# A change to a kernel

A Trainium2 kernel in raw Bass. Each change is traced through the code before it is run; then its result is given, and at the end why.

## The inputs

From the reference program:

~~~python
D_MODEL = 1024
BATCH = 1
SEQ = 256
DEPTH = 1
MEM_LEN = 256
POOL_WINDOWS = (2, 4, 8, 16)
POOL_GROUPS = 4
POOL_GROUP_DIM = D_MODEL // 8
POOL_DIM = POOL_GROUPS * POOL_GROUP_DIM
MLA_HEADS = 8
QK_NOPE_DIM = 128
QK_ROPE_DIM = 64
V_HEAD_DIM = 128
Q_LORA_RANK = 384
KV_LORA_RANK = 256
MLA_V_DIM = MLA_HEADS * V_HEAD_DIM
ROPE_THETA = 10000.0
Q_BLOCK = 128
XATTN_HEADS = 4
XATTN_HEAD_DIM = 128
XATTN_DIM = XATTN_HEADS * XATTN_HEAD_DIM
N_BRANCHES = 3
IN_SPLIT_SIZES = (POOL_DIM, Q_LORA_RANK, KV_LORA_RANK, QK_ROPE_DIM, XATTN_DIM, N_BRANCHES * D_MODEL)
D_IN = sum(IN_SPLIT_SIZES)
N_GROUPS = 4
EXPERTS_PER_GROUP = 8
N_EXPERTS = N_GROUPS * EXPERTS_PER_GROUP
TOP_K = 2
D_EXPERT = D_MODEL // 4
MOE_BLOCK = 128
RMS_EPS = 1e-6
NEG_INF = -1e30
N_HEADS = 16
HEAD_DIM = D_MODEL // N_HEADS
N_MIXERS = 2
CHUNK = 64
LEFT_CHUNKS = 8
BAND = (LEFT_CHUNKS + 1) * CHUNK
REL_CLIP = 128
N_REL = (CHUNK - 1) + REL_CLIP + 1
N_A_LAYERS = (DEPTH + N_MIXERS - 1) // N_MIXERS
def setup_inputs(seed=0):
    out = dict(first_inputs(seed))
    for name, value in second_inputs(seed + 1).items():
        if name != "x":
            out[name + "_2"] = value
    return out
def setup_inputs(seed=0):
    import zlib
    import numpy as np
    out = dict(_drawn_inputs(seed))
    spreads = {}
    factors = {'gate_b': 3.337,
     'mem_norm_g': 2.777,
     'b_router_group': 8.0,
     'b_router_expert': 2.71,
     'g_post_mix_2': 3.501,
     'g_pre_ffn_2': 3.595,
     'g_post_ffn_2': 4.84}
    for name, (base, spread) in spreads.items():
        noise = np.random.default_rng([zlib.crc32(name.encode()), seed]).standard_normal(out[name].shape)
        drawn = base * np.exp(spread * noise) if base else spread * noise
        out[name] = __import__('jax').numpy.asarray(drawn.astype(out[name].dtype))
    for name, factor in factors.items():
        out[name] = (out[name] * factor).astype(out[name].dtype)
    return out
~~~

## The kernel

This version passes the check below. Parts that the changes do not touch are left out, as marked.

~~~python
from contextlib import ExitStack
import numpy as np
import concourse.bass as bass
from concourse import mybir
F = mybir.dt.float32
FR = mybir.dt.float32r
I32 = mybir.dt.int32
ALU = mybir.AluOpType
ACT = mybir.ActivationFunctionType
AX = mybir.AxisListType.X
P = 128
RAW = 8
DENSE = 5
EXT = 10
BIG = 4
PIECES = 4
AHEAD = 3
FILL_X = 2
# ... lines 19 to 25 stand in the diff
EPS = 1e-6
MAGIC = 12582912.0
ABSENT = 3.0e38
TAKEN = 2.0e38
PI_IN = 3.1415925
TWO_PI_1 = 6.28125
TWO_PI_2 = float(np.float32(2 * np.pi - 6.28125))
TWO_PI_3 = float(2 * np.pi - 6.28125 - float(np.float32(2 * np.pi - 6.28125)))
C_ID, C_TRI, C_ONE, C_MASK, C_IOTA, C_RANK, C_INVF, C_END = np.cumsum([0, 128, 128, 1, 256, 32, 4, 32]).tolist()
G_MIX, G_MEM, G_Q, G_KV, G_POOL, G_MIX2, G_FFN2, G_ROUTE, G_FIN, G_EXP, G_END = np.cumsum([0, 8, 8, 3, 2, 4, 8, 8, 8, 8, 8]).tolist()
# ... lines 36 to 60 left out
    def up(self, name, *key):
        if name not in self.sems:
            self.sems[name] = self.semaphore("p_" + name.replace(" ", "_"))
        n = self.count[name] = self.count.get(name, 0) + 1
        assert self.real or (name, key) not in self.value, (name, key)
        self.value[name, key] = n
        self.latest = (self.sems[name], n)
        return self.sems[name], 1
    def at(self, name, *key):
        return (self.sems[name], self.value[name, key]) if self.real else (None, 1)
    def own(self):
        return self.latest
class Counting:
    engine = None
# ... lines 75 to 81 left out
        self.unit, self.first, self.rows, self.k0, self.last = unit, first, rows, k0, last
class Weights:
# ... lines 84 to 86 left out
    def split(self, key, *srcs, k0=0, total=None):
        self.run.setdefault(key, [])
        self.total[key] = total or sum(s.shape[1] for s in srcs)
        for src in srcs:
            k, n = src.shape[1], int(np.prod(src.shape[2:]))
            per = max(1, 1024 // n)
            for a in range(0, k, per):
                rows = min(per, k - a)
                self.run[key].append(len(self.pieces))
                self.pieces.append(Piece(len(self.units), a, rows, k0, k0 + rows == self.total[key]))
                k0 += rows
            self.units.append((src, (k, n), True))
    def whole(self, key, src):
        self.raws[key], self.key[len(self.units)] = len(self.units), key
        self.units.append((src, tuple(src.shape[1:]), False))
    def plan(self):
        freed = [u for u in range(self.dense_end) if self.units[u][2]]
        self.slot, self.before, self.nth = [0] * self.dense_end, [None] * self.dense_end, []
# ... lines 105 to 130 left out
        for z, (src, _, _) in zip(self.slot, self.units):
# ... lines 132 to 134 left out
        for q, p in enumerate(self.pieces):
            self.final[p.unit] = q
def weights(w_in, w_uq, w_uk, w_uv, pool_w, w_mem_kv, w_br_pool, w_br_mla, w_br_mem, w_out, w_gate_e, w_up_e,
            w_down_e, w_qkv, w_o, w_gate, w_up, w_down, cst_pool):
    wt = Weights()
# ... lines 140 to 147 stand in the diff
    wt.split("pool", *rows4(w_in[0], 0, 512))
    uq = w_uq[0].rearrange("(k p) (h c) -> p k h c", p=P, h=8)
    wt.split("uqr", uq[:, :, :, 128:192])
    wt.whole("poolc", cst_pool.rearrange("p (k n) -> p k n", k=8))
    wt.whole("poolw", pool_w[0].rearrange("g c d -> c g d"))
    for a in range(2):
        wt.split(("uqn", a), uq[:, :, 4 * a:4 * a + 4, 0:128])
# ... lines 155 to 171 left out
    wt.dense_end, wt.dense_pieces = len(wt.units), len(wt.pieces)
# ... lines 173 to 176 left out
    wt.expert_end = len(wt.units)
# ... lines 178 to 191 left out
def whole(steps):
    for _ in steps:
        pass
def beside(main, fill, n):
    for _ in main:
        for _ in range(n):
            next(fill, None)
def build(nc, x, mem, positions, w_in, gate_b, w_uq, w_uk, w_uv, pool_w, w_mem_kv, w_br_pool, w_br_mla,
          w_br_mem, w_out, w_gate_e, w_up_e, w_down_e, w_qkv, w_o, w_gate, w_up, w_down,
          gvec, grow, w_route, b_route, rel_ext, cst, cst_pool, out, force_general=False):
# ... lines 202 to 206 left out
def program(nc, ctx, x, mem, positions, gate_b, gvec, grow, w_route, b_route, rel_ext, cst, out, wt,
            w_gate_e, w_up_e, w_down_e, force_general):
    def sb(name, shape, dt=F):
        return ctx.enter_context(nc.sbuf_tensor(name, shape, dt))
    def sem(name):
        return ctx.enter_context(nc.semaphore(name))
    points = Points(sem)
    up, at, own = points.up, points.at, points.own
    bank = [ctx.enter_context(nc.psum_tensor(f"ps{i}", [P, 512], F)) for i in range(8)]
    raw = sb("raw", [P, RAW, 2048])
    with ExitStack() as rounded:
        wh, wl, fra, frb = (rounded.enter_context(nc.sbuf_tensor(n, s, FR)) for n, s in (
            ("wh", [P, PIECES, 1024]), ("wl", [P, PIECES, 1024]), ("fra", [P, 8192]), ("frb", [P, 4096])))
    ext = sb("ext", [P, EXT, 2048])
    hT = [fra[:, a:a + 2048].rearrange("p (t n) -> p t n", t=8) for a in (0, 2048)]
    mT = [fra[:, a:a + 2048].rearrange("p (t n) -> p t n", t=8) for a in (4096, 6144)]
# ... lines 223 to 227 left out
    X = sb("X", [P, 2, 1024])
    H = sb("H", [P, 2, 1024])
    junk = sb("junk", [P, 1024])
    C = sb("C", [P, C_END])
    G = sb("G", [P, G_END])
    st = sb("st", [P, 96])
    big = sb("big", [P, 9984])
    S3 = sb("S3", [P, 3, 512])
    cs = sb("cs", [P, 2, 2, 32])
    posi = sb("posi", [P, 2], I32)
# ... lines 238 to 240 left out
    S = [S3[:, i, :] for i in range(3)]
    scr = S3[:, 0:2, :].rearrange("p a n -> p (a n)")
    PT = [junk[:, 0:512], junk[:, 512:1024]]
    PT4 = [big[:, 8192 + 384 * z:8576 + 384 * z] for z in range(4)]
    ident = C[:, C_ID:C_ID + P]
    half = st[:, 88:90]
    posf = st[:, 92:94]
    cosb, sinb = cs[:, 0, :, :], cs[:, 1, :, :]
    def rms(name):
        k = st[:, RMS[name]:RMS[name] + 8]
        return k[:, 0:4], k[:, 4:8]
# ... lines 252 to 256 left out
    xkT = big[:, 0:1024].rearrange("p (t n) -> p t n", t=4)
    xv = big[:, 1024:2048].rearrange("p (t n) -> p t n", t=2)
    xqT = big[:, 2048:3072].rearrange("p (t n) -> p t n", t=4)
    krT = [big[:, 4352 + 256 * a:4608 + 256 * a] for a in range(2)]
    qrT = big[:, 4864:5888].rearrange("p (t n) -> p t n", t=4)
    qnT = big[:, 5888:7936].rearrange("p (t n) -> p t n", t=8)
    knT = big[:, 7936:9984].rearrange("p (t n) -> p t n", t=8)
    vv = H
    lat = big[:, 5888:6656].rearrange("p (i n) -> p i n", i=2)
# ... lines 266 to 272 stand in the diff
    pT = gb[:, 0, :].rearrange("p (g n) -> p g n", g=4)
    gbt = [gb[:, 0, 0:512], gb[:, 0, 512:1024]]
    gts = [[gb[:, 1, 0:512], gb[:, 1, 512:1024]], [S[0], S[1]]]
    wr = junk[:, 512:800].rearrange("p (k n) -> p k n", k=8)
    brow = rt[:, 16:52]
    x1T = big[:, 512:2560].rearrange("p (t n) -> p t n", t=8)
# ... lines 279 to 298 left out
    tri, ones = C[:, C_TRI:C_TRI + P], C[:, C_ONE:C_ONE + 1].to_broadcast([P, P])
# ... lines 300 to 317 left out
    def piece_view(q):
        p = wt.pieces[q]
        return slot_view(p.unit)[:, p.first:p.first + p.rows, :]
    s_slot = [sem(f"s_slot{z}") for z in range(RAW + EXT + BIG + 1)]
    def landed(u):
        return s_slot[wt.slot[u]], wt.nth[u]
    def released(u):
        if wt.units[u][2]:
# ... lines 326 to 332 stand in the diff
    last = {key: run[-1] for key, run in wt.run.items()}
    LATE = wt.dense_pieces
    branches = [(br, c) for br in (0, 2, 1) for c in range(2)]
    f_go, f_w, f_t, f_h, f_g, f_s, f_a, f_y, f_end, f_done = (
        sem(n) for n in ("f_go", "f_w", "f_t", "f_h", "f_g", "f_s", "f_a", "f_y", "f_end", "f_done"))
    limit = -1 if force_general else CAP
    rr = rms("pre")[1][:, 2:4]
    krow = rt[:, 64:320]
    diag = rt[:, 320:576]
    turned_rows = [S[i].rearrange("p (k n) -> p k n", k=4) for i in range(2)]
# ... lines 343 to 350 stand in the diff
    def pooled(g):
        return at("taken", "poolc") if g == 3 else at("pooled", g)
    def mixed_at(h):
        return at("taken", "poolw") if h == 3 else at("mixed", h)
    def sync(e, real):
        def fetch(u):
            if wt.before[u] is not None:
                e.wait_ge(*released(wt.before[u]))
            src, dst = wt.units[u][0], slot_view(u)
            if len(src.shape) == 4:
                for a in range(src.shape[1]):
                    e.dma_start(dst[:, a, :].rearrange("p (b c) -> p b c", b=src.shape[2]), src[:, a]).then_inc(
                        s_slot[wt.slot[u]], 16)
            else:
                e.dma_start(dst, src).then_inc(s_slot[wt.slot[u]], 16)
        def load(name, dst, src):
            e.dma_start(dst, src).then_inc(s_load[name], 16)
        def gate_bias(n):
# ... lines 369 to 372 left out
                e.wait_ge(*at("biased", n - 2, 1))
            if n == 4:
                e.wait_ge(*at("values", "m", 7))
# ... lines 376 to 389 stand in the diff
            return wt.pieces[wt.run[key][0]].unit
        def expert(n):
            if n == 3:
                e.wait_ge(*at("values", "m", 7))
            if n == 6:
                e.wait_ge(*at("piece", last["br", 2, 1]))
# ... lines 396 to 398 left out
            if n == 10:
                e.wait_ge(*at("piece", last["br", 1, 1]))
            if n == 16:
                e.wait_ge(*at("piece", wt.half_use))
            if n == 18:
                e.wait_ge(*at("piece", last["out", 1]))
# ... lines 405 to 453 left out
    def tensor(e, real):
        tenant = {}
        def enter(b, *freed):
            if tenant.get(b):
                e.wait_ge(*at(*tenant[b]))
            tenant[b] = freed
        def warm(n, b, src=None):
            src = C if src is None else src
            enter(b)
            for _ in range(n):
                e.matmul(bank[b][:, 0:P], src[:, 0:P], src[:, 0:P], start=True, stop=True)
        def turn(name, src, nt, banks, ready, freed="lo", only=None):
            n = 0
            for a in range(0, nt, 4) if only is None else only:
                for i in range(2):
                    k = min(4, nt - a)
                    b = banks[n]
                    n += 1
                    enter(b, freed, name, a, i)
                    for point in ready[i]:
                        e.wait_ge(*point)
# ... lines 475 to 480 stand in the diff
            return t
        def tokens(key, d, y, freed, ready=(), later=()):
            yh, yl = y
            cols = wt.units[wt.pieces[wt.run[key][0]].unit][1][1]
            for q in wt.run[key]:
                p = wt.pieces[q]
                h, l = halves(q)
                for point in ready if p.k0 == 0 else later if p.k0 == 4 else ():
                    e.wait_ge(*point)
                e.wait_ge(*at("wl", q))
                if p.k0 == 0:
                    enter(2 * d, *freed, 0)
                order = [(kk, i) for kk in range(p.rows) for i in range(2)]
                for kk, i in sorted(order, key=lambda s: s[1]) if p.last else order:
                    if (p.k0 + kk, i) == (0, 1):
                        enter(2 * d + 1, *freed, 1)
                    k, sl = p.k0 + kk, slice(P * i, P * i + P)
                    t = two_term(bank[2 * d + i][:, 0:cols], ((yh[:, k, sl], h[:, kk]), (yl[:, k, sl], h[:, kk]),
                                                              (yh[:, k, sl], l[:, kk])), k == 0, k == wt.total[key] - 1)
                    if p.last and (kk, i) == (p.rows - 1, 0):
                        t.then_inc(*up("piece", q, 0))
                t.then_inc(*up("piece", q))
                yield
        def features(key, b0, y, freed, ready=(), later=(), row=None):
            yh, yl = y
            m = wt.units[wt.pieces[wt.run[key][0]].unit][1][1] // P
            for q in wt.run[key]:
                p = wt.pieces[q]
                h, l = halves(q)
                for point in ready if p.k0 == 0 else later if p.k0 == 4 else ():
                    e.wait_ge(*point)
                e.wait_ge(*at("wl", q))
                for kk in range(p.rows):
                    if row:
                        e.wait_ge(*at(*row, p.k0 + kk))
                    for j in range(m):
                        k, sl = p.k0 + kk, slice(P * j, P * j + P)
                        if k == 0 and j % 2 == 0:
                            enter(b0 + j // 2, *freed, j // 2)
                        t = two_term(bank[b0 + j // 2][:, 256 * (j % 2):256 * (j % 2) + 256],
                                     ((h[:, kk, sl], yh[:, k]), (h[:, kk, sl], yl[:, k]), (l[:, kk, sl], yh[:, k])),
                                     k == 0 and j % 2 == 0, k == wt.total[key] - 1, check=False)
                t.then_inc(*up("piece", q))
                yield
        def attention(name, heads, scores, columns, values):
            for step in range(heads + 3):
                if step < heads:
                    scores(step, 4)
                if 0 <= step - 2 < heads:
# ... lines 530 to 532 left out
                    for n, c in enumerate(columns):
                        t = e.transpose(bank[5][:, P * n:P * n + P], S[h % 3][:, c:c + P], ident)
                    t.then_inc(*up("turned", name, h))
                if step >= 3:
                    values(step - 3)
# ... lines 538 to 553 stand in the diff
                             stop=True)
            t.then_inc(*up("scores", "x", h))
        def x_values(h):
            enter(6 + h % 2, "finished", "x", h)
# ... lines 558 to 562 left out
        def latents():
# ... lines 564 to 571 left out
            e.wait_ge(*at("kr turns"))
# ... lines 573 to 625 left out
        def branch(n, y, ready, d=0):
# ... lines 627 to 661 left out
        for _ in range(2):
# ... lines 663 to 666 left out
        for _ in range(2):
            next(out[0])
        turn("merged", merged, 8, (6, 7), [[at("merged", 5, 1)], []], only=(4,))
        for _ in range(2):
# ... lines 671 to 781 left out
        def quarter(c):
            first = dict(ready=[at("lo", "pre", 0, 1)], later=[at("lo", "pre", 4, 1)]) if c == 0 else {}
# ... lines 784 to 827 left out
        def wide(q, acc, freed, y, first, final, ready):
            h, l = halves(q)
            e.wait_ge(*ready)
            e.wait_ge(*at("wl", q))
            for i in range(2):
                for c in range(2):
# ... lines 834 to 837 left out
                    t = two_term(bank[2 * c + i][:, :], ((a, wh_), (b, wh_), (a, wl_)), first, final)
                    if final and (i, c) != (1, 1):
                        t.then_inc(*up("piece", q, i, c))
            t.then_inc(*up("piece", q))
# ... lines 842 to 853 stand in the diff
        fill = other_quarters()
        for step, _ in enumerate(pairs()):
            if step < 12:
                for _ in range(FILL_B[step]):
                    next(fill)
            if step in TILE_AT:
                o_tile(TILE_AT[step])
# ... lines 861 to 873 stand in the diff
                     c == 10 and k == 1, at("al", c))
        for c in range(12):
            if c < 11:
                whole(features(("fg", c), 4 + 2 * (c % 2), hT, ("scaled gate", c), row=("lo", "ffn") if c == 0 else None))
                whole(features(("fu", c), 5 + 2 * (c % 2), hT, ("a", c)))
# ... lines 879 to 909 left out
    def scalar(e, real):
        split, limit_q = [0], [LATE]
        def split_to(n):
            while split[0] <= min(n, limit_q[0] - 1):
                q = split[0]
                p = wt.pieces[q]
                if p.first == 0:
                    e.wait_ge(*landed(p.unit))
                if q == LATE:
                    for u in under_split.values():
                        e.wait_ge(*released(u))
                if q >= PIECES:
                    e.wait_ge(*at("piece", q - PIECES))
                e.copy(halves(q)[0], piece_view(q)).then_inc(*up("wh", q))
                split[0] += 1
        def stream(key):
            for q in wt.run[key]:
                split_to(q + AHEAD)
                yield
        def square(acc, part, scratch, *point, scale=1.0):
            e.activation(scratch[:, 0:part.shape[-1]], part, ACT.Square, scale=scale, accum_out=acc).then_inc(
                *up("squared", *point))
        def keep(dst, b, key, *point):
            e.wait_ge(*key)
            e.copy(dst, b).then_inc(*up("kept", *point))
        def two(b):
            return bank[b][:, :].rearrange("p (j n) -> p j n", j=2)
        def high(name, dst, nt, banks, gcol, only=None):
            n = 0
            for a in range(0, nt, 4) if only is None else only:
                for i in range(2):
                    k = min(4, nt - a)
                    v = bank[banks[n]][:, 0:k * P].rearrange("p (k n) -> p k n", k=k)
                    n += 1
                    o = dst[:, a:a + k, P * i:P * i + P]
                    e.wait_ge(*at("turn", name, a, i))
                    if gcol is None:
                        t = e.copy(o, v)
                    else:
# ... lines 949 to 954 stand in the diff
                    h = step - 2
                    e.wait_ge(*at("turned", name, h))
                    e.copy(to[h % len(to)][:, 0:width], bank[b][:, 0:width]).then_inc(*up("PT", name, h))
# ... lines 958 to 969 left out
        def x_exps(h):
            e.wait_ge(*at("maximum", "x", h))
            for i in range(2):
                t = e.activation(S[h % 3][:, 256 * i:256 * i + 256], bank[4][:, 256 * i:256 * i + 256], ACT.Exp,
                                 bias=mx(h)[:, i:i + 1], scale=float(128 ** -0.5), accum_out=sums(h)[0][:, i:i + 1])
            t.then_inc(*up("exp", "x", h))
        def finish(name, dst):
            def take(h):
# ... lines 978 to 998 stand in the diff
        for j in range(2):
            keep(xqT[:, 2 * j:2 * j + 2, :], two(j), at("piece", last["xq"]), "xq", j)
        def latents():
            yield from stream("qd")
            for i in range(2):
                e.wait_ge(*(at("piece", last["qd"], 0) if i == 0 else at("piece", last["qd"])))
# ... lines 1005 to 1011 left out
            for i in range(2):
                e.wait_ge(*at("piece", last["kvd"]))
                e.wait_ge(*at("squared", "q", 1) if i == 0 else own())
# ... lines 1015 to 1018 left out
            for i in range(2):
                for j in range(2):
                    t = e.activation(ck[0][:, j, P * i:P * i + P], bank[6][:, 256 * i + P * j:256 * i + P * j + P], ACT.Copy,
                                     scale=G[:, G_KV + j:G_KV + j + 1])
# ... lines 1023 to 1079 left out
        for _ in range(2):
# ... lines 1081 to 1084 left out
        for _ in range(2):
            next(out[0])
        high("merged", mo[0], 8, (6, 7), None, only=(4,))
        for _ in range(2):
# ... lines 1089 to 1098 left out
        for i in range(2):
            e.activation(H[:, i, :].rearrange("p (k c) -> p k c", k=8), X[:, i, :].rearrange("p (c k) -> p k c", k=8), ACT.Copy,
                         scale=rms("h2")[1][:, i:i + 1]).then_inc(*up("h2", i))
# ... lines 1102 to 1173 left out
        for step, _ in enumerate(attention("r", 16, 384, causal_exps("r"), r_finish, 6, PT4)):
# ... lines 1175 to 1179 left out
            if step in TILE_AT:
                k = TILE_AT[step]
                split_to(wt.run["o", k // 2][k % 2] + AHEAD)
        q_o = wt.run["o", 3][1]
        for i in range(2):
            for c in range(2):
                e.wait_ge(*(at("piece", q_o) if (i, c) == (1, 1) else at("piece", q_o, i, c)))
# ... lines 1187 to 1196 stand in the diff
            square(rms("ffn")[0][:, i:i + 1], X[:, i, :], junk, "ffn", i, scale=1 / 32)
        for c in range(12):
            z = c % 2
            if c < 11:
# ... lines 1201 to 1203 left out
                e.wait_ge(*at("scaled gate", c, 0))
# ... lines 1205 to 1212 left out
        for i in range(2):
            for c in range(2):
                e.wait_ge(*(at("piece", q_f) if (i, c) == (1, 1) else at("piece", q_f, i, c)))
                e.wait_ge(*(at("squared", "ffn", 1) if (i, c) == (0, 0) else own()))
                square(rms("out")[0][:, 2 * c + i:2 * c + i + 1], bank[2 * c + i][:, :], junk, "out", c, i, scale=1 / 32)
    def general_scalar(e):
        e.wait_ge(f_t, 1)
        for n, (a, i) in enumerate((a, i) for a in (0, 4) for i in range(2)):
            for j in range(4):
                t = e.activation(h2T[:, a + j, P * i:P * i + P], bank[4 + n][:, P * j:P * j + P], ACT.Copy,
                                 scale=G[:, G_EXP + a + j:G_EXP + a + j + 1])
# ... lines 1224 to 1229 left out
    def vector(e, real):
        split, limit_q = [0], [LATE]
        def split_to(n):
            while split[0] <= min(n, limit_q[0] - 1):
                q = split[0]
                h, l = halves(q)
                e.wait_ge(*at("wh", q))
                e.tensor_tensor(l, piece_view(q), h.bitcast(F), ALU.subtract).then_inc(*up("wl", q))
                split[0] += 1
        def stream(key):
# ... lines 1240 to 1252 stand in the diff
                for i in range(2):
                    k = min(4, nt - a)
                    v = bank[banks[n]][:, 0:k * P].rearrange("p (k n) -> p k n", k=k)
                    n += 1
                    h, l = (d[:, a:a + k, P * i:P * i + P] for d in dst)
                    e.wait_ge(*at("hi", name, a, i))
                    if gcol is None:
                        t = e.tensor_tensor(l, v, h.bitcast(F), ALU.subtract)
                    else:
                        for j in range(k):
                            t = e.scalar_tensor_tensor(l[:, j, :], v[:, j, :], G[:, gcol + a + j:gcol + a + j + 1],
                                                       h[:, j, :].bitcast(F), ALU.mult, ALU.subtract)
                    t.then_inc(*up("lo", name, a, i))
# ... lines 1266 to 1283 left out
        def x_soften(h):
# ... lines 1285 to 1288 left out
            e.tensor_scalar(mx(h), mx(h), float(128 ** -0.5), None, ALU.mult).then_inc(*up("maximum", "x", h))
# ... lines 1290 to 1294 left out
        def m_soften(h):
            e.wait_ge(*at("scores", "m", h))
            masked("m", h, bank[4], (C[:, C_MASK + P:C_MASK + 2 * P], C[:, C_MASK:C_MASK + 2 * P]), -float(192 ** -0.5))
        def finish(name, dst):
            def take(h):
                e.wait_ge(*at("out hi", name, h))
# ... lines 1301 to 1343 stand in the diff
            yield
            e.wait_ge(*at("factor", "q", 0))
            for i in range(2):
                e.tensor_scalar(lat[:, i, :], bank[2 + i][:, 0:384], rms("q")[1][:, i:i + 1], None, ALU.mult).then_inc(
# ... lines 1348 to 1352 left out
            e.wait_ge(*at("factor", "kv", 0))
            e.wait_ge(*at("sines"))
            for i in range(2):
                src, tm = bank[i], L3[2][:, 128 * i:128 * i + 128]
                e.tensor_scalar(lat2[:, i, :], src[:, 0:256], rms("kv")[1][:, i:i + 1], None, ALU.mult)
                x1, x2, ct, sn = src[:, 256:288], src[:, 288:320], cosb[:, i, :], sinb[:, i, :]
# ... lines 1359 to 1361 left out
                e.tensor_tensor(tm[:, 96:128], x1, sn, ALU.mult).then_inc(*up("roped k", i))
# ... lines 1363 to 1382 left out
            for i in range(2):
                v = bank[i][:, :].rearrange("p (h c) -> p h c", h=8)
                x1, x2 = v[:, :, 0:32], v[:, :, 32:64]
# ... lines 1386 to 1458 left out
        for _ in range(2):
# ... lines 1460 to 1463 left out
        for _ in range(2):
            next(out[0])
        low("merged", mo, 8, (6, 7), None, only=(4,))
        for _ in range(2):
# ... lines 1468 to 1470 left out
        def first_residual(c, i):
            xs = X[:, i, 512 * c:512 * c + 512]
            e.wait_ge(*(at("piece", last["out", c], 0) if i == 0 else at("piece", last["out", c])))
            e.tensor_tensor(xs, xs, bank[2 * c + i][:, :], ALU.add).then_inc(*up("x1", c, i))
# ... lines 1475 to 1594 left out
        for c in range(2):
            for i in range(2):
                cols = slice(512 * c, 512 * c + 512)
                e.wait_ge(*at("combined", i, c))
                e.tensor_tensor(MO[:, i, cols], X[:, i, cols], bank[4 + 2 * i + c][:, :], ALU.add).then_inc(*up("MO", i, c))
# ... lines 1600 to 1603 left out
        def low_rows(a):
            gain = G[:, G_MIX2 + a:G_MIX2 + a + 4].unsqueeze(2).to_broadcast([P, 4, P])
            for i in range(2):
                e.wait_ge(*at("turn", "pre", a, i))
                if a:
                    e.wait_ge(*at("lo", "pre", 0, i))
# ... lines 1610 to 1613 left out
            split_to(LATE + a // 4)
            for i in range(2):
                l, h = (t[:, a:a + 4, P * i:P * i + P] for t in (hT[1], hT[0]))
                e.wait_ge(*at("hi", "pre", a, i))
# ... lines 1618 to 1631 stand in the diff
                                   krow.unsqueeze(1).to_broadcast([P, 2, 256]), ALU.mult, ALU.mult).then_inc(
                                       *up("kept q", c, 0))
        def keep_k(c):
            e.wait_ge(*at("piece", last["k", c]))
            e.tensor_tensor(kT[:, 2 * c:2 * c + 2, :], bank[1][:, :].rearrange("p (j n) -> p j n", j=2),
                            krow.unsqueeze(1).to_broadcast([P, 2, 256]), ALU.mult).then_inc(*up("kept k", c, 0))
# ... lines 1638 to 1665 left out
        vals = stream(("v", 0))
# ... lines 1667 to 1672 left out
        for step, _ in enumerate(attention("r", 16, r_soften, causal_parts, r_finish)):
# ... lines 1674 to 1681 left out
        def add_normed(name, row, ready):
            e.wait_ge(*ready)
            for i in range(2):
                for c in range(2):
                    e.wait_ge(*at("squared", name, c, i))
                    e.tensor_tensor(H[:, i, 512 * c:512 * c + 512], bank[2 * c + i][:, :],
                                    gb[:, row, 512 * c:512 * c + 512], ALU.mult).then_inc(*up("gained " + name, i, c))
            for i in range(2):
                e.wait_ge(*at("gained " + name, i, 1))
                e.wait_ge(*at("factor", name, i))
                for c in range(2):
                    xs = X[:, i, 512 * c:512 * c + 512]
# ... lines 1694 to 1703 stand in the diff
                e.wait_ge(*at("al", c - 1))
            e.wait_ge(*at("piece", last["fg", c]))
            e.tensor_tensor(S[0].rearrange("p (j n) -> p j n", j=2),
                            bank[4 + 2 * (c % 2)][:, :].rearrange("p (j n) -> p j n", j=2),
                            krow.unsqueeze(1).to_broadcast([P, 2, 256]), ALU.mult).then_inc(*up("scaled gate", c, 0))
        for c in range(12):
            z = c % 2
            if c < 11:
# ... lines 1712 to 1715 left out
                if c == 0:
                    e.wait_ge(*at("factor", "ffn", 1))
# ... lines 1718 to 1720 left out
                e.wait_ge(*at("piece", last["fu", c]))
# ... lines 1722 to 1756 left out
    def gpsimd(e, real):
        def root(name, i, width, n=1, more=False):
            ss, r = rms(name)
            if more:
                e.tensor_tensor(ss[:, i:i + n], ss[:, i:i + n], ss[:, i + 2:i + 2 + n], ALU.add).then_inc(*up("sum", name, i))
                e.wait_ge(*own())
            e.tensor_scalar(ss[:, i:i + n], ss[:, i:i + n], 1.0 / width, EPS, ALU.mult, ALU.add).then_inc(
                *up("mean", name, i))
            e.wait_ge(*own())
            e.tensor_tensor(r[:, i:i + n], ss[:, i:i + n], half[:, 0:n], ALU.pow).then_inc(*up("factor", name, i))
        e.memset(gb[:, 0, 0:P], 0.0).then_inc(*up("zeroed"))
        e.memset(half, -0.5).then_inc(*up("half"))
        e.wait_ge(*have("gvec"))
# ... lines 1770 to 1780 stand in the diff
        e.wait_ge(*at("squared", "h2", 1, 1))
        root("h2", 0, 1024, 2, more=True)
        for i in range(2):
            e.wait_ge(*at("squared", "fin", i))
            root("fin", i, 1024)
        for i in range(2):
            e.wait_ge(*at("squared", "pre", i))
            root("pre", i, 1024)
        e.wait_ge(*own())
        e.tensor_tensor(rr, rms("fin")[1][:, 0:2], rms("pre")[1][:, 0:2], ALU.mult).then_inc(*up("factors"))
        e.wait_ge(*have("bias"))
        e.memset(bias[0:64, :, 192:256], NEG).then_inc(*up("bias masked"))
        def root_of_means(name, i, eps):
            ss, r = rms(name)
            e.wait_ge(*at("squared", name, 1, i))
            e.tensor_scalar(ss[:, i:i + 1], ss[:, i:i + 1], ss[:, i + 2:i + 3], eps, ALU.add, ALU.add).then_inc(
                *up("mean", name, i))
            e.wait_ge(*own())
            e.tensor_tensor(r[:, i:i + 1], ss[:, i:i + 1], half[:, 0:1], ALU.pow).then_inc(*up("factor", name, i))
# ... lines 1800 to 1806 left out
            e.tensor_tensor(r[:, i:i + 1], ss[:, i:i + 1], half[:, 0:1], ALU.pow).then_inc(*up("factor", "ffn", i))
# ... lines 1808 to 1818 left out
    def _(e):
# ... lines 1820 to 1822 left out
    def _(e):
# ... lines 1824 to 1826 left out
    def _(e):
# ... lines 1828 to 1830 left out
    def _(e):
# ... lines 1832 to 1834 left out
    def _(e):
# ... lines 1836 to 1873 left out
~~~

## The check

Each version is built for the chip and then run in the instruction-level simulator with its race detector on. The run must end, and the outputs must be finite and agree with the reference within bounds. A version can fail by a data race, a semaphore race, a deadlock, NaN or inf, wrong values, a read of memory that it has not written, or a refusal by the build. The simulator fills memory that was never written with NaN and refuses most reads of bytes that still belong to an earlier tile.

## Change 1, to the kernel above

~~~diff
--- before.py
+++ after.py
@@ -19,7 +19,9 @@
 FILL_M = 2
 FILL_B = (1, 2, 1, 2) * 3
 TILE_AT = {12: 0, 13: 1, 14: 2, 15: 3, 16: 4, 17: 5, 18: 6}
-WARM = (24, 16, 12, 9, 14, 4)
+WARM = (15, 3, 12, 9, 14, 4)
+MEM_AT = ((4, 0), (5, 0), (6, 0), (7, 0), (2, 0), (3, 0), (2, 1), (3, 1))
+X_AT = ((4, 0), (5, 0), (6, 0), (7, 0), (4, 1), (5, 1), (6, 1), (7, 1))
 FFN_AT = ((0, 0), (1, 0), (2, 0), (3, 0), (6, 0), (7, 0), (0, 1), (1, 1))
 CAP = 32
 NEG = -1.0e30
@@ -140,8 +142,9 @@
     def rows4(w, c0, c1):
         v = w.rearrange("(k p) n -> p k n", p=P)[:, :, c0:c1]
         return [v[:, a:min(a + 4, v.shape[1])] for a in range(0, v.shape[1], 4)]
-    for c in range(2):
-        wt.split(("mkv", c), *rows4(w_mem_kv[0], 512 * c, 512 * c + 512))
+    first, *rest = rows4(w_mem_kv[0], 0, 512)
+    wt.split(("mkv", 0), first[:, 0:2], first[:, 2:4], *rest)
+    wt.split(("mkv", 1), *rows4(w_mem_kv[0], 512, 1024))
     wt.split("xq", *rows4(w_in[0], 1216, 1728))
     wt.split("qd", *rows4(w_in[0], 512, 896))
     wt.split("kvd", *rows4(w_in[0], 896, 1216))
@@ -266,7 +269,7 @@
     kr = big[:, 6656:6912].rearrange("p (i n) -> p i n", i=2)
     lat2 = big[:, 6912:7424].rearrange("p (i n) -> p i n", i=2)
     square_ = big[:, 7424:7936]
-    fr = [big[:, a:a + 64].rearrange("p (i c) -> p i c", i=2) for a in (8000, 8064)]
+    fr = [big[:, a:a + 64].rearrange("p (i c) -> p i c", i=2) for a in (8000, 8064, 8128)]
     L3 = [big[:, 8448 + 512 * z:8960 + 512 * z] for z in range(3)]
     merged = big[:, 0:2048].rearrange("p (i n) -> p i n", i=2)
     uu = big[:, 2048:3072].rearrange("p (i n) -> p i n", i=2)
@@ -326,7 +329,7 @@
             return at("wl", wt.final[u])
         key = wt.key[u]
         return at("taken", key[0], key[1] // 4) if key[0] in ("eg", "eu", "ed") else at("taken", key)
-    s_load = {n: sem("s_" + n) for n in ("mem0", "mem1", "gvec", "cst", "x0", "x1", "pos", "gate0", "gate1",
+    s_load = {n: sem("s_" + n) for n in ("ident", "mem0", "mem1", "gvec", "cst", "x0", "x1", "pos", "gate0", "gate1",
                                          "gfin", "wr", "br", "pm", "pf", "bias", "out")}
     def have(name, n=1):
         return s_load[name], 16 * n
@@ -343,8 +346,8 @@
     under_split = {wt.key[u][0:1] + (wt.key[u][1] // 4,): u
                    for u in range(wt.expert_end) for z in range(4)
                    if wt.slot[u] == RAW + z and RAW + z not in wt.slot[u + 1:wt.expert_end]}
-    def ffn_rows(k):
-        b, half_ = FFN_AT[k]
+    def rows_at(place):
+        b, half_ = place
         return bank[b][:, 256 * half_:256 * half_ + 256]
     def causal_parts(s):
         return s[:, 0:128], s[:, 128:384]
@@ -376,14 +379,18 @@
                 load("wr", wr, w_route.rearrange("p (k n) -> p k n", k=8))
             load(f"gate{n % 2}", gbt[n % 2], gate_b[0, br:br + 1, 512 * c:512 * c + 512].to_broadcast([P, 512]))
         mv, xs, ov = (v.rearrange("a (i p) n -> p (a i) n", p=P) for v in (mem, x, out))
-        for i in range(2):
-            load(f"mem{i}", H[:, i, :], mv[:, i, :])
+        fetch(0)
+        load("ident", C[:, 0:C_TRI], cst[:, 0:C_TRI])
         load("gvec", G[:, :], gvec)
-        load("cst", C[:, :], cst)
-        for u in range(DENSE):
+        load("mem0", H[:, :, 0:512], mv[:, :, 0:512])
+        fetch(1)
+        load("mem1", H[:, :, 512:1024], mv[:, :, 512:1024])
+        fetch(2)
+        for i in range(2):
+            load(f"x{i}", X[:, i, :], xs[:, i, :])
+        for u in range(3, DENSE):
             fetch(u)
-        for i in range(2):
-            load(f"x{i}", X[:, i, :], xs[:, i, :])
+        load("cst", C[:, C_TRI:C_END], cst[:, C_TRI:C_END])
         load("pos", posi[:, :], positions)
         load("br", brow, b_route.to_broadcast([P, 36]))
         def first_unit(*key):
@@ -475,6 +482,20 @@
                     for j in range(k):
                         t = e.transpose(bank[b][:, P * j:P * j + P], src[:, i, P * (a + j):P * (a + j) + P], ident)
                     t.then_inc(*up("turn", name, a, i))
+        def turn_tiles(name, src, table, tiles, ready):
+            for b, k in {table[k][0]: k for k in tiles}.items():
+                enter(b, "lo", name, k)
+            for i in range(2):
+                e.wait_ge(*ready[i])
+                for k in tiles:
+                    t = e.transpose(rows_at(table[k])[:, P * i:P * i + P], src[:, i, P * k:P * k + P], ident)
+            t.then_inc(*up("turn", name, tiles[0]))
+        def spread(name, b):
+            enter(b, name, 0)
+            e.wait_ge(*at("diag", name))
+            for i in range(2):
+                t = e.matmul(bank[b][:, P * i:P * i + P], ones, diag[:, P * i:P * i + P], start=True, stop=True)
+            t.then_inc(*up("spread", name))
         def two_term(o, pairs, first, final, check=True):
             for n, (a, w) in enumerate(pairs):
                 t = e.matmul(o, a, w, start=first and n == 0, stop=final and n == 2, skip_group_check=not check)
@@ -538,16 +559,26 @@
                 yield
         e.wait_ge(*at("zeroed"))
         warm(WARM[0], 4, gb[:, 0, :])
+        e.wait_ge(*have("ident"))
+        for tiles in ((0, 1), (2, 3)):
+            turn_tiles("mem", H, MEM_AT, tiles, [have("mem0")] * 2)
+        warm(WARM[1], 0)
+        keys_ = features(("mkv", 0), 0, mT, ("kept xk",), row=("lo", "mem"))
+        next(keys_)
+        turn_tiles("mem", H, MEM_AT, (4, 5, 6, 7), [have("mem1")] * 2)
+        whole(keys_)
+        vals = tokens(("mkv", 1), 1, mT, ("kept", "xv"))
+        next(vals)
         e.wait_ge(*have("cst"))
-        turn("mem", H, 8, (4, 5, 6, 7), [[at("scaled", "mem", i)] for i in range(2)])
-        warm(WARM[1], 0)
-        whole(features(("mkv", 0), 0, mT, ("kept", "xk"), [at("lo", "mem", 0, 1)], [at("lo", "mem", 4, 1)]))
-        whole(tokens(("mkv", 1), 1, mT, ("kept", "xv")))
-        turn("x", H, 8, (4, 5, 6, 7), [[at("scaled", "x", i)] for i in range(2)])
-        whole(features("xq", 0, hT, ("kept", "xq"), [at("lo", "x", 0, 1)], [at("lo", "x", 4, 1)]))
+        spread("mem row", 4)
+        next(vals)
+        turn_tiles("x", H, X_AT, range(8), [at("scaled", "x", i) for i in range(2)])
+        whole(vals)
+        whole(features("xq", 0, hT, ("kept", "xq"), row=("lo", "x")))
         def x_scores(h, b):
             enter(b, "exp", "x", h)
             if h == 0:
+                e.wait_ge(*at("kept xk", 1))
                 e.wait_ge(*at("kept", "xq", 1))
             for i in range(2):
                 t = e.matmul(bank[b][:, 256 * i:256 * i + 256], xqT[:, h, P * i:P * i + P], xkT[:, h, :], start=True,
@@ -842,12 +873,6 @@
         def o_tile(k):
             wide(wt.run["o", k // 2][k % 2], 0, "gained o", (mT[0][:, k, :], mT[1][:, k, :]), k == 0, k == 7,
                  at("finished", "r", k))
-        def spread(name, b):
-            enter(b, name, 0)
-            e.wait_ge(*at("diag", name))
-            for i in range(2):
-                t = e.matmul(bank[b][:, P * i:P * i + P], ones, diag[:, P * i:P * i + P], start=True, stop=True)
-            t.then_inc(*up("spread", name))
         for n, _ in enumerate(quarter(0)):
             if n == 4:
                 spread("krow", 6)
@@ -861,13 +886,7 @@
         o_tile(7)
         warm(WARM[3], 4)
         for tiles in ((0, 1, 2, 3), (4, 5), (6, 7)):
-            for k in tiles:
-                enter(FFN_AT[k][0], "lo", "ffn", k)
-            for i in range(2):
-                e.wait_ge(*at("added", "o", i, tiles[0] // 4))
-                for k in tiles:
-                    t = e.transpose(ffn_rows(k)[:, P * i:P * i + P], X[:, i, P * k:P * k + P], ident)
-            t.then_inc(*up("turn", "ffn", tiles[0]))
+            turn_tiles("ffn", X, FFN_AT, tiles, [at("added", "o", i, tiles[0] // 4) for i in range(2)])
         def ffn_down(c):
             for k in range(2):
                 wide(wt.run["fd", c][k], 0, "gained out", (ah[c % 2][:, k, :], al[c % 2][:, k, :]), c == 0 and k == 0,
@@ -949,6 +968,11 @@
                         for j in range(k):
                             t = e.activation(o[:, j, :], v[:, j, :], ACT.Copy, scale=G[:, gcol + a + j:gcol + a + j + 1])
                     t.then_inc(*up("hi", name, a, i))
+        def high_tiles(name, dst, table, tiles, group, gcol):
+            for k in tiles:
+                e.wait_ge(*at("turn", name, group))
+                e.activation(dst[:, k, :], rows_at(table[k]), ACT.Copy, scale=G[:, gcol + k:gcol + k + 1]).then_inc(
+                    *up("hi", name, k))
         def attention(name, heads, width, exps, finish, b=5, to=PT):
             for step in range(heads + 3):
                 if 0 <= step - 2 < heads:
@@ -978,21 +1002,30 @@
                 e.wait_ge(*at("values", name, h))
                 e.copy(dst[:, h, :], bank[6 + h % 2][:, 0:256]).then_inc(*up("out hi", name, h))
             return take
-        e.wait_ge(*have("mem0"))
-        square(rms("mem")[0][:, 0:1], H[:, 0, :], junk, "mem", 0)
+        split_to(0)
         e.wait_ge(*have("gvec"))
-        high("mem", mT[0], 8, (4, 5, 6, 7), G_MEM)
-        split_to(0)
+        for tiles in ((0, 1), (2, 3), (4, 5), (6, 7)):
+            high_tiles("mem", mT[0], MEM_AT, tiles, min(tiles[0], 4), G_MEM)
+            split_to(1 + tiles[0] // 2)
+        for i in range(2):
+            e.wait_ge(*have(f"x{i}"))
+            if i:
+                e.wait_ge(*own())
+            square(rms("x")[0][:, i:i + 1], X[:, i, :], junk, "x", i)
+        for i in range(2):
+            e.wait_ge(*own())
+            square(rms("mem")[0][:, i:i + 1], H[:, i, :], junk, "mem", i)
         whole(stream(("mkv", 0)))
-        e.wait_ge(*have("x0"))
-        e.wait_ge(*at("squared", "mem", 0))
-        square(rms("x")[0][:, 0:1], X[:, 0, :], junk, "x", 0)
-        for j in range(2):
-            keep(xkT[:, 2 * j:2 * j + 2, :], two(j), at("piece", last["mkv", 0]), "xk", j)
-        whole(stream(("mkv", 1)))
-        high("x", hT[0], 8, (4, 5, 6, 7), G_MIX)
-        for i in range(2):
-            keep(xv[:, i, :], bank[2 + i][:, :], at("piece", last["mkv", 1]), "xv", i)
+        vals = stream(("mkv", 1))
+        for _ in range(2):
+            next(vals)
+        high_tiles("x", hT[0], X_AT, range(8), 0, G_MIX)
+        whole(vals)
+        e.wait_ge(*at("factor", "mem", 0))
+        for i in range(2):
+            e.wait_ge(*at("piece", last["mkv", 1]))
+            e.activation(xv[:, i, :], bank[2 + i][:, :], ACT.Copy, scale=rms("mem")[1][:, i:i + 1]).then_inc(
+                *up("kept", "xv", i))
         e.wait_ge(*at("angles"))
         e.activation(cs[:, :, :, :], cs[:, :, :, :], ACT.Sin).then_inc(*up("sines"))
         whole(stream("xq"))
@@ -1187,10 +1220,8 @@
                 if (i, c) != (0, 0):
                     e.wait_ge(*own())
                 square(rms("o")[0][:, 2 * c + i:2 * c + i + 1], bank[2 * c + i][:, :], junk, "o", c, i, scale=1 / 32)
-        for k in range(8):
-            e.wait_ge(*at("turn", "ffn", (0, 4, 6)[(k >= 4) + (k >= 6)]))
-            e.activation(hT[0][:, k, :], ffn_rows(k), ACT.Copy, scale=G[:, G_FFN2 + k:G_FFN2 + k + 1]).then_inc(
-                *up("hi", "ffn", k))
+        for tiles in ((0, 1, 2, 3), (4, 5), (6, 7)):
+            high_tiles("ffn", hT[0], FFN_AT, tiles, tiles[0], G_FFN2)
         split_to(q_o + AHEAD)
         for i in range(2):
             e.wait_ge(*(at("squared", "o", 1, 1) if i == 0 else own()))
@@ -1240,13 +1271,19 @@
             for q in wt.run[key]:
                 split_to(q + AHEAD)
                 yield
-        def square(acc, part, *point):
-            e.tensor_tensor_reduce(scr[:, 0:part.shape[-1]], part, part, 1.0, 0.0, ALU.mult, ALU.add, acc).then_inc(
-                *up("squared dve", *point))
-        def scaled(name, dst, src, i):
-            e.wait_ge(*at("factor", name, i))
-            e.tensor_scalar(dst[:, i, :], src[:, i, :], rms(name)[1][:, i:i + 1], None, ALU.mult).then_inc(
-                *up("scaled", name, i))
+        def low_tiles(name, dst, table, tiles, gcol):
+            for k in tiles:
+                e.wait_ge(*at("hi", name, k))
+                e.scalar_tensor_tensor(dst[1][:, k, :], rows_at(table[k]), G[:, gcol + k:gcol + k + 1],
+                                       dst[0][:, k, :].bitcast(F), ALU.mult, ALU.subtract).then_inc(*up("lo", name, k))
+        def spread(name, factors):
+            for i in range(2):
+                t = e.tensor_scalar(diag[:, P * i:P * i + P], ident, factors[:, i:i + 1], None, ALU.mult)
+            t.then_inc(*up("diag", name))
+        def spread_row(name, b):
+            e.wait_ge(*at("spread", name))
+            e.tensor_copy(krow, bank[b][:, 0:256]).then_inc(*up(name, 0))
+            e.wait_ge(*own())
         def low(name, dst, nt, banks, gcol, only=None):
             n = 0
             for a in range(0, nt, 4) if only is None else only:
@@ -1301,43 +1338,31 @@
                 e.tensor_tensor(dst[1][:, h, :], bank[6 + h % 2][:, 0:256],
                                 dst[0][:, h, :].bitcast(F), ALU.subtract).then_inc(*up("finished", name, h))
             return take
-        e.wait_ge(*have("mem1"))
-        square(rms("mem")[0][:, 1:2], H[:, 1, :], "mem")
-        for i in range(2):
-            scaled("mem", H, H, i)
-        low("mem", mT, 8, (4, 5, 6, 7), G_MEM)
         split_to(0)
+        for tiles in ((0, 1), (2, 3), (4, 5), (6, 7)):
+            low_tiles("mem", mT, MEM_AT, tiles, G_MEM)
+            split_to(1 + tiles[0] // 2)
+        e.wait_ge(*at("factor", "x", 0))
+        e.wait_ge(*at("turn", "mem", 4))
+        e.wait_ge(*at("squared", "mem", 1))
+        for i in range(2):
+            e.tensor_scalar(H[:, i, :], X[:, i, :], rms("x")[1][:, i:i + 1], None, ALU.mult).then_inc(*up("scaled", "x", i))
+        split_to(5)
+        e.wait_ge(*at("factor", "mem", 0))
+        e.wait_ge(*have("ident"))
+        spread("mem row", rms("mem")[1])
         whole(stream(("mkv", 0)))
-        e.wait_ge(*have("x1"))
-        e.wait_ge(*at("squared dve", "mem"))
-        square(rms("x")[0][:, 1:2], X[:, 1, :], "x")
-        e.wait_ge(*at("turn", "mem", 4, 1))
-        for i in range(2):
-            scaled("x", H, X, i)
-        e.wait_ge(*have("pos"))
+        spread_row("mem row", 4)
+        for j in range(2):
+            e.wait_ge(*at("piece", last["mkv", 0]))
+            e.tensor_tensor(xkT[:, 2 * j:2 * j + 2, :], bank[j][:, :].rearrange("p (j n) -> p j n", j=2),
+                            krow.unsqueeze(1).to_broadcast([P, 2, 256]), ALU.mult).then_inc(*up("kept xk", j))
+        vals = stream(("mkv", 1))
+        for _ in range(2):
+            next(vals)
+        low_tiles("x", hT, X_AT, range(8), G_MIX)
+        whole(vals)
         e.wait_ge(*have("cst"))
-        e.tensor_copy(posf, posi[:, :]).then_inc(*up("angle", "positions"))
-        e.wait_ge(*own())
-        for i in range(2):
-            t = e.tensor_scalar(fr[0][:, i, :], C[:, C_INVF:C_INVF + 32], posf[:, i:i + 1], None, ALU.mult)
-        t.then_inc(*up("angle", "raw"))
-        for f, shift in ((0, 0.25), (1, 0.0)):
-            o = cs[:, f, :, :]
-            e.wait_ge(*own())
-            e.tensor_scalar(fr[1], fr[0], float(1 / (2 * np.pi)), shift, ALU.mult, ALU.add).then_inc(*up("angle", f, "turns"))
-            for c in (MAGIC, -MAGIC):
-                e.wait_ge(*own())
-                e.tensor_scalar(fr[1], fr[1], c, None, ALU.add).then_inc(*up("angle", f, c))
-            for n, c in enumerate((TWO_PI_1, TWO_PI_2, TWO_PI_3)):
-                e.wait_ge(*own())
-                e.scalar_tensor_tensor(o, fr[1], -c, fr[0] if n == 0 else o, ALU.mult, ALU.add).then_inc(*up("angle", f, n))
-            if f == 0:
-                e.wait_ge(*own())
-                e.tensor_scalar(o, o, float(np.pi / 2), None, ALU.add).then_inc(*up("angle", f, "cosine"))
-            e.wait_ge(*own())
-            e.tensor_scalar(o, o, PI_IN, -PI_IN, ALU.min, ALU.max).then_inc(*(up("angles") if f else up("angle", f, "in")))
-        whole(stream(("mkv", 1)))
-        low("x", hT, 8, (4, 5, 6, 7), G_MIX)
         whole(stream("xq"))
         def latents():
             yield from stream("qd")
@@ -1618,14 +1643,6 @@
                 e.tensor_tensor(l, turned_rows[i], h.bitcast(F), ALU.subtract).then_inc(*up("lo", "pre", a, i))
         low_rows(0)
         low_rows(4)
-        def spread(name, factors):
-            for i in range(2):
-                t = e.tensor_scalar(diag[:, P * i:P * i + P], ident, factors[:, i:i + 1], None, ALU.mult)
-            t.then_inc(*up("diag", name))
-        def spread_row(name, b):
-            e.wait_ge(*at("spread", name))
-            e.tensor_copy(krow, bank[b][:, 0:256]).then_inc(*up(name, 0))
-            e.wait_ge(*own())
         def keep_q(c):
             e.wait_ge(*at("piece", last["q", c]))
             e.scalar_tensor_tensor(qT[:, 2 * c:2 * c + 2, :], bank[0][:, :].rearrange("p (j n) -> p j n", j=2), 0.125,
@@ -1694,10 +1711,7 @@
                     e.scalar_tensor_tensor(xs, H[:, i, 512 * c:512 * c + 512], rms(name)[1][:, i:i + 1], xs, ALU.mult,
                                            ALU.add).then_inc(*up("added", name, i, c))
         add_normed("o", 0, have("pm"))
-        for k in range(8):
-            e.wait_ge(*at("hi", "ffn", k))
-            e.scalar_tensor_tensor(hT[1][:, k, :], ffn_rows(k), G[:, G_FFN2 + k:G_FFN2 + k + 1], hT[0][:, k, :].bitcast(F),
-                                   ALU.mult, ALU.subtract).then_inc(*up("lo", "ffn", k))
+        low_tiles("ffn", hT, FFN_AT, range(8), G_FFN2)
         split_to(wt.run["o", 3][1] + AHEAD)
         def scaled_gate(c):
             if c:
@@ -1770,11 +1784,33 @@
         e.tensor_tensor(G[:, G_MIX2:G_MIX2 + 8], G[:, G_MIX2:G_MIX2 + 8], G[:, G_FIN:G_FIN + 8], ALU.mult).then_inc(
             *up("gains"))
         e.wait_ge(*own())
-        for name in ("mem", "x"):
-            e.wait_ge(*at("squared", name, 0))
-            root(name, 0, 1024)
-            e.wait_ge(*at("squared dve", name))
-            root(name, 1, 1024)
+        for name in ("x", "mem"):
+            e.wait_ge(*at("squared", name, 1))
+            root(name, 0, 1024, 2)
+        e.wait_ge(*have("pos"))
+        e.wait_ge(*have("cst"))
+        e.tensor_copy(posf, posi[:, :]).then_inc(*up("angle", "positions"))
+        e.wait_ge(*own())
+        for i in range(2):
+            t = e.tensor_scalar(fr[0][:, i, :], C[:, C_INVF:C_INVF + 32], posf[:, i:i + 1], None, ALU.mult)
+        t.then_inc(*up("angle", "raw"))
+        for f, shift in ((0, 0.25), (1, 0.0)):
+            o = cs[:, f, :, :]
+            e.wait_ge(*own())
+            e.tensor_scalar(fr[1], fr[0], float(1 / (2 * np.pi)), shift, ALU.mult, ALU.add).then_inc(*up("angle", f, "turns"))
+            for c in (MAGIC, -MAGIC):
+                e.wait_ge(*own())
+                e.tensor_scalar(fr[1], fr[1], c, None, ALU.add).then_inc(*up("angle", f, c))
+            for n, c in enumerate((TWO_PI_1, TWO_PI_2, TWO_PI_3)):
+                e.wait_ge(*own())
+                e.tensor_scalar(fr[2], fr[1], -c, None, ALU.mult).then_inc(*up("angle", f, n, "part"))
+                e.wait_ge(*own())
+                e.tensor_tensor(o, fr[2], fr[0] if n == 0 else o, ALU.add).then_inc(*up("angle", f, n))
+            if f == 0:
+                e.wait_ge(*own())
+                e.tensor_scalar(o, o, float(np.pi / 2), None, ALU.add).then_inc(*up("angle", f, "cosine"))
+            e.wait_ge(*own())
+            e.tensor_scalar(o, o, PI_IN, -PI_IN, ALU.min, ALU.max).then_inc(*(up("angles") if f else up("angle", f, "in")))
         for name, width in (("q", 384), ("kv", 256)):
             e.wait_ge(*at("squared", name, 1))
             root(name, 0, width, 2)
~~~

### Trace

1. Hunks in order.
- `WARM` shrinks; `MEM_AT` and `X_AT` name (bank, half) places in banks 2-7.
- The `("mkv", 0)` weights become three units of 2, 2 and 4 rows.
- `fr` gains a third buffer at big 8128:8192.
- `s_load` gains "ident"; `ffn_rows` becomes `rows_at`.
- Sync: ident loads as C[:, 0:128] and the rest of C later; mem loads by column halves; fetches interleave.
- Tensor: `turn_tiles`, a moved `spread`, raw mem transposed, a "mem row" spread in bank 4, x turned inside `vals`.
- Scalar: `high_tiles`, all four squares, xv scaled on evacuation.
- Vector: `low_tiles`, xkT multiplied by krow, sine argument work removed.
- GpSimd: roots two columns wide, and the sine argument work.

2. Pieces. n = 512, so per = 2. Units 0 and 1 give pieces 0 and 1, unit 2 gives 2 and 3, units 3-4 give 4-7, and xq gives 8-11. `total` sums to 8, so `k0 + rows == self.total[key]` marks piece 3 last. The DENSE five fetches now cover exactly the mem weights, and xq starts at unit 5. Its fetch is in left-out sync lines, and `plan` is partly unseen.

3. Loads. mem0 fills H[:, :, 0:512], which tiles 0-3 read for both i; `[have("mem0")] * 2` covers that. Tiles 4-7 read columns 512:1024 after mem1. ident is 0:128 and C_TRI is 128, so the two loads are disjoint and meet at no gap. Each load has its own semaphore, so 16 means the whole load landed.

4. Does anything read late parts of C too soon? Tensor `ones` in `spread("mem row", 4)` follows `e.wait_ge(*have("cst"))`. GpSimd reads C_INVF after its own cst wait. Vector's diag uses only ident, after `have("ident")`. `warm(WARM[1], 0)` reads C 0:128 after ident. Nothing is left unguarded here.

5. Banks of mem. Tiles 0-3 go to 4, 5, 6, 7 half 0. Group (4,5,6,7) goes to 2, 3, 2, 3; the dict gives {2: 6, 3: 7}, so tenants are lo mem 6 and lo mem 7. The later `tokens(("mkv", 1), 1, ...)` enters banks 2 and 3 and waits those; vector works in order, so tiles 4 and 5 are read by then. The spread enters bank 4 after lo mem 0. X turns enter bank 4 after ("mem row", 0), and banks 5-7 after lo mem 1, 2, 3. All freed tenants are waited for.

6. Accumulation bits. `next(keys_)` leaves groups open in banks 0 and 1 while transposes write banks 2 and 3; `vals` leaves 2 and 3 open while the spread and x turns write 4-7. The Trainium skill's PSUM page limits the clear to the bank written, so no open group loses its bits.

7. Deadlock by hand.
- Scalar copies wh 0, takes hi mem 0-1, wh 1, hi 2-3, wh 2, hi 4-5, wh 3, hi 6-7, then wh 4, which waits piece 0.
- Tensor issues piece 0 after wl 0 and lo mem 0, 1, before turning tiles 4-7. Vector supplies both first.
- Turn mem 4 needs only mem1 and fresh banks. Pieces 1-3 need wl 1-3 and lo 2-7, all reached.
- Scalar then squares, then `stream(("mkv", 0))` reaches wh 6, waiting pieces 1 and 2.
- Vector, after `scaled x`, does wl 5, diag, wl 6, then waits the spread. Tensor before the spread does piece 4 (wl 4, present).
- Scalar's two `next(vals)` do wh 7 and wh 8, waiting pieces 3 and 4, both before the x turn. Vector's two do wl 7 and 8.
- Tensor's x turn needs piece 5 (wl 5) and scaled x; then pieces 6 and 7 have wl 6 and 7. The last trip, wh 10, waits piece 6. No cycle appears.

8. H reuse. Vector overwrites H with scaled x. Readers are mem transposes and scalar mem squares; `at("turn", "mem", 4)` and `at("squared", "mem", 1)` both precede the write. Scalar's own read of H has no direct load wait, yet it waited turn mem 4, which tensor issued after mem0 and mem1. The order is transitive.

9. Squares. Each writes junk; `own()` orders x0, x1, mem0, mem1. GpSimd waits `squared name 1` and roots two columns, with half[:, 0:2] wide enough. Printed consumers use factor index 0 only.

10. Is the deferred mem normalisation right? xk is feature by token, so the token factor varies along the free axis. `ones` times diag gives factor[n] on all partitions, and krow multiplies bank[j]. xv is token by feature, so the per-partition scale rms("mem")[1][:, i] fits. G_MEM is still applied per feature row. The algebra holds.

11. krow and diag occupy rt 64:576. Declaration of rt is left out; brow, loaded at start, is rt 16:52 and does not overlap. The later "krow" use of diag follows vector's own earlier wait on the spread, so TensorE's earlier read of it is ordered.

12. xk readers. `features` frees with ("kept xk",) plus j//2, matching `up("kept xk", j)`. `x_scores` waits `kept xk` 1. xv is covered, since `kept xq` comes later on the same scalar semaphore.

13. Sine work on GpSimd. It touches only SBUF. Each dependent step follows `own()`; the first two products write separate halves with one increment, and each core keeps FIFO order. fr[2] is rewritten only after the add finishes. Splitting the fused step changes the result negligibly. Does fr meet knT at 7936:9984? Scalar's sines wait angles, and vector's latent stage waits sines before it goes on.

14. Two halves of one bank. hi x 4 on ScalarE reads bank 4 half 1 while lo x 0 on VectorE may still read half 0; nothing orders them. The earlier ffn table avoids this, since turning tile 6 waits lo ffn 0. The Trainium skill's PSUM page says even two reads collide on the chip. Both are reads, so no data order is violated. In time, lo 0 trails hi 0 and hi 4 comes four evacuations later, but vector may be delayed by wl 8. Mem tiles 4 and 6 share bank 2 likewise, with wh 3 in between. Whether the detector counts reads is not shown by printed lines. This stays open as a possible conflict, not a certain one.

15. Weighing. Waits, tenants, ring reuse and algebra close. The riskiest new write, scaled x into H, is closed by `e.wait_ge(*at("squared", "mem", 1))` with the turn wait. The remaining doubt is the read-read bank sharing of step 14. The forecast is a pass, with a data race as the main alternative.

Verdict before the run: it passes the check (chance of passing: 77 in 100).

### Result

The version failed with a data race.

~~~text
PsumBankConflict: PSUM bank conflict (core 0): DVE READ(ps2) and the earlier Activation READ(ps2) both use PSUM bank 2, partitions 0-31, and nothing orders them: the earlier instruction is Activation instruction #11 and engine DVE is only synchronized with Activation instructions through #8.
Prior Instruction I-5776 : ACT Activation wait:S[p_turn]>=3 out=[dt.float32r@fra_set+5632:[[8192, 128], [1, 256]]] in=[dt.float32@ps2_set+256:[[512, 128], [1, 256]], 0, dt.float32@G_set+14:[[65, 128], [1, 1]], 0] func=ActivationFunctionType.Copy  update:S[p_hi]++1
Current Instruction I-6848 : DVE TensorScalarPtr wait:S[p_hi]>=5 out=[dt.float32r@fra_set+7168:[[8192, 128], [1, 256]]] in=[dt.float32@ps2_set:[[512, 128], [1, 256]], dt.float32@G_set+12:[[65, 128], [1, 1]], dt.float32@fra_set+5120:[[8192, 128], [1, 256]]] op0=AluOpType.mult reverse0=False op1=AluOpType.subtract reverse1=False apply_transpose=False is_tensor_scalar_addr=False is_scalar_tensor_tensor=True is_tensor_tensor_scan=False negate_second_output=False  update:S[p_lo]++1
~~~

## Trying a fix

Step 14 found this. DVE's `ps2_set` read with `G_set+12` is lo mem 4; Activation #11's `ps2_set+256` read is hi mem 6. Nothing orders the pair. Mem 7 and x 4-7 share the slip, so `high_tiles` must wait for the first half's lo.

~~~diff
--- before.py
+++ after.py
@@ -972,4 +972,7 @@
             for k in tiles:
                 e.wait_ge(*at("turn", name, group))
+                b, half_ = table[k]
+                if half_:
+                    e.wait_ge(*at("lo", name, table.index((b, 0))))
                 e.activation(dst[:, k, :], rows_at(table[k]), ACT.Copy, scale=G[:, gcol + k:gcol + k + 1]).then_inc(
                     *up("hi", name, k))
~~~

Each second half is now read by ScalarE only after VectorE has finished the first, and its own lo already waits for its hi. The new waits form no cycle: lo mem 4 and 5 need only hi 4, hi 5 and wh 2, and lo x 0-3 need work up to wh 8, all issued earlier. For ffn the wait repeats what the turns imply. The main risk is a hidden fault in later code, such as the rt or fr reuse. Chance of passing: 82 in 100.

The patched version passed the check.

The run confirms that the added wait removes the reported conflict and that the whole patched version ends with right values in the simulator; it was not run on a chip. It is a cure and keeps both tables and the whole reordering. It gives up the freedom of ScalarE's second-half reads to run beside VectorE's first-half reads of the same bank. The x part was not tested alone. The printed lines show no further place to mend.

## Why change 1 failed

The rule is in the Trainium skill's PSUM page: two engines may not use one bank and quadrant at once, reads included, so each such pair needs an order.

Before the change, `turn` raised one point per bank, and `high` raised its `hi` only after its last read of that bank. `low` waited for that `hi`, and `enter` held the next transposes until `lo` was done.

A chip can be harmed: the page measured collisions of a ScalarE read with a VectorE read returning wrong data. Whether these two overlap in time is not run.

The trace in hindsight. Step 14 named the pair, "Mem tiles 4 and 6 share bank 2 likewise", and cited the page's rule on reads, but discounted it: "Both are reads, so no data order is violated", and the detector's view of reads was left open. That was the error, and step 15 carried it into a forecast of a pass. "wh 3 in between" is ScalarE work and gives no order with VectorE.

Step 5's "All freed tenants are waited for" holds for TensorE's reuse of the banks but does not cover this fault. The dict never registers lo mem 4 or 5, and `enter` only delays TensorE's reuse of a bank; it says nothing about two readers released by one turn point.

Step 14's x pair, hi 4 against lo 0 in bank 4, was a second place with the same slip, and the wait in `high_tiles` of the patched version orders it too. The `FFN_AT` table was already safe because tiles 6 and 7 form a later group whose `enter` waits for lo ffn 0 and 1.

To carry over. When one increment releases several tiles to a ScalarE reader and a VectorE reader, check whether two of those tiles share a PSUM bank in the same 32-partition quadrant. The same check holds for any two different engines that access PSUM, by reads or by writes. Disjoint halves and read-only access do not excuse an unordered pair.
